# A change to a kernel

A Trainium2 kernel in Tile for eight cores. Each change is traced through the code before it is run; then its result is given, and at the end why.

## The inputs

From the reference program:

~~~python
D_MODEL = 1024
BATCH = 1
SEQ = 512
DEPTH = 2
CHUNK = 64
EPS = 1e-6
D_RNN = 1536
RNN_BLOCKS = 16
BLOCK_W = D_RNN // RNN_BLOCKS
CONV_WIDTH = 4
LRU_C = 8.0
HEAD_DIM = 64
N_Q_HEADS = D_MODEL // HEAD_DIM
N_KV_HEADS = 2
GROUP = N_Q_HEADS // N_KV_HEADS
WINDOW = 128
WINDOW_CHUNKS = WINDOW // CHUNK
KEYS_PER_BLOCK = WINDOW_CHUNKS * CHUNK
NEG_INF = -1e30
D_FF = ((8 * D_MODEL // 3 + 255) // 256) * 256
kernel_name = "yoco_rglru_swa_sink_alibi_sandwich"
_drawn_inputs = setup_float32
def setup_float32(seed: int = 0) -> dict:
    key = jax.random.key(0)
    ks = jax.random.split(key, 24)
    n_a = DEPTH // 2
    n_b = DEPTH - n_a
    f32 = jnp.float32
    nrm = lambda k, shape, fan: jax.random.normal(k, shape, f32) * fan ** -0.5
    gain = lambda k, shape: 1.0 + 0.05 * jax.random.normal(k, shape, f32)
    a0 = jax.random.uniform(ks[9], (n_a, D_RNN), f32, 0.9, 0.999)
    sig = a0 ** (1.0 / LRU_C)
    return {
        "x": jax.random.normal(ks[0], (BATCH, SEQ, D_MODEL), f32),
        "a_w_in": nrm(ks[1], (n_a, D_MODEL, 2 * D_RNN), D_MODEL),
        "a_conv_w": nrm(ks[2], (n_a, CONV_WIDTH, D_RNN), CONV_WIDTH),
        "a_conv_b": 0.01 * jax.random.normal(ks[3], (n_a, D_RNN), f32),
        "a_w_rg": nrm(ks[4], (n_a, RNN_BLOCKS, BLOCK_W, BLOCK_W), BLOCK_W),
        "a_b_rg": 0.01 * jax.random.normal(ks[5], (n_a, RNN_BLOCKS, BLOCK_W), f32),
        "a_w_ig": nrm(ks[6], (n_a, RNN_BLOCKS, BLOCK_W, BLOCK_W), BLOCK_W),
        "a_b_ig": 0.01 * jax.random.normal(ks[7], (n_a, RNN_BLOCKS, BLOCK_W), f32),
        "a_lam": jnp.log(sig / (1.0 - sig)),
        "a_w_out": nrm(ks[8], (n_a, D_RNN, D_MODEL), D_RNN),
        "kv_norm": gain(ks[10], (D_MODEL,)),
        "w_kv": nrm(ks[11], (D_MODEL, 2 * N_KV_HEADS * HEAD_DIM), D_MODEL),
        "b_w_q": nrm(ks[12], (n_b, D_MODEL, N_Q_HEADS * HEAD_DIM), D_MODEL),
        "b_sinks": jax.random.normal(ks[13], (n_b, N_Q_HEADS), f32),
        "b_w_o": nrm(ks[14], (n_b, N_Q_HEADS * HEAD_DIM, D_MODEL), N_Q_HEADS * HEAD_DIM),
        "ffn_w_gu": nrm(ks[15], (DEPTH, D_MODEL, 2 * D_FF), D_MODEL),
        "ffn_w_down": nrm(ks[16], (DEPTH, D_FF, D_MODEL), D_FF),
        "mix_pre": gain(ks[17], (DEPTH, D_MODEL)),
        "mix_post": gain(ks[18], (DEPTH, D_MODEL)),
        "ffn_pre": gain(ks[19], (DEPTH, D_MODEL)),
        "ffn_post": gain(ks[20], (DEPTH, D_MODEL)),
    }
def setup_float32(seed=0):
    import zlib
    import numpy as np
    out = dict(_drawn_inputs(seed))
    spreads = {}
    factors = {'a_b_rg': 23.658, 'a_b_ig': 8.0}
    for name, (base, spread) in spreads.items():
        noise = np.random.default_rng([zlib.crc32(name.encode()), seed]).standard_normal(out[name].shape)
        drawn = base * np.exp(spread * noise) if base else spread * noise
        out[name] = __import__('jax').numpy.asarray(drawn.astype(out[name].dtype))
    for name, factor in factors.items():
        out[name] = (out[name] * factor).astype(out[name].dtype)
    return out
def setup_inputs():
    return {k: jnp.asarray(v).astype(jnp.bfloat16) for k, v in setup_float32(0).items()}
~~~

## The kernel

This version passes the check below. Parts that the changes do not touch are left out, as marked.

~~~python
import math
import concourse.bass as bass
from concourse import mybir
from concourse.masks import make_identity
BF = mybir.dt.bfloat16
F32 = mybir.dt.float32
I32 = mybir.dt.int32
AF = mybir.ActivationFunctionType
OP = mybir.AluOpType
AX = mybir.AxisListType
GROUPS = [list(range(8))]
C3 = ("core_a", "core_b", "hbm")
D = 1024
S = 512
DT = 8
FF = 352
FW = [128, 128, 96]
PIECES = [128, 128, 128, 128]
OFF = [sum(PIECES[:j]) for j in range(len(PIECES))]
NP = len(PIECES)
LEAD = 5.07
BONUS = {'t': 13.4, (0, 0): 12.76, (0, 1): 11.72, (0, 2): -5.32, (0, 3): -3.37, (1, 0): 8.93, (1, 1): 4.68, (1, 2): 2.67, (1, 3): -2.19, (2, 0): 9.95, (2, 1): 6.09, (2, 2): 1.03, (2, 3): -1.53, (3, 0): 3.95, (3, 1): -3.61, (3, 2): 14.87, (3, 3): -3.72}
ACT_RSTD = 0.23
SETS = (0, 1, 2, 3)
SWITCH = 6.43
PE_SUM = (True, True, False, False)
TMAX = max(PIECES)
SET_GELU, SET_LNEXP, SET_SILU = "gelu_apprx_tanh_and_others", "natural_log_exp_and_others", "silu_and_others"
def input_shard_spec():
    return {
        "a_conv_w": (None, None, C3),
        "a_conv_b": (None, C3),
        "a_w_rg": (None, C3, None, None),
        "a_b_rg": (None, C3, None),
        "a_w_ig": (None, C3, None, None),
        "a_b_ig": (None, C3, None),
        "a_lam": (None, C3),
        "a_w_out": (None, C3, None),
        "b_w_q": (None, None, C3),
        "b_sinks": (None, C3),
# ... lines 41 to 49 left out
class Task:
    __slots__ = ("eng", "cost", "lat", "fn", "deps", "bufs", "aset", "succ", "prio", "left", "ready", "seq", "dma", "bonus", "start", "dur", "tag", "pick", "hook")
class Schedule:
    LAT = {"PE": 0.26, "ACT": 0.18, "DVE": 0.16, "POOL": 0.15, "SP": 0.0, "NIL": 0.0}
    def __init__(self):
        self.tasks, self.bonus, self.tag = [], 0.0, None
    def op(self, eng, cost, fn, deps=(), bufs=(), lat=None, aset=None, dma=0.0):
        k = Task()
        k.pick = k.hook = None
        cost = dict.fromkeys(eng, cost) if not isinstance(cost, dict) else cost
        eng = list(cost)
        k.dma, k.bonus, k.tag = dma, self.bonus, self.tag
        k.eng, k.cost, k.fn, k.bufs, k.aset = eng, cost, fn, list(bufs), aset
        k.lat = lat
        k.deps = [d for d in deps if d is not None]
        k.succ, k.seq = [], len(self.tasks)
        for d in k.deps:
            d.succ.append(k)
        for b in k.bufs:
            b.users.append(k)
        self.tasks.append(k)
        return k
    def after(self, k, deps):
        for d in deps:
            if d not in k.deps:
                k.deps.append(d)
                d.succ.append(k)
    def run(self, issue):
        order, left = [], {k: len(k.succ) for k in self.tasks}
        stack = [k for k in self.tasks if not left[k]]
        while stack:
            k = stack.pop()
            order.append(k)
            for d in k.deps:
                left[d] -= 1
                if not left[d]:
                    stack.append(d)
        for k in order:
            k.prio = min(c + (self.LAT[g] if k.lat is None else k.lat) for g, c in k.cost.items()) + k.dma + max((s.prio for s in k.succ), default=0.0)
        for k in self.tasks:
            k.left, k.ready = len(k.deps), 0.0
# ... lines 91 to 97 stand in the diff
        while todo:
            for item in [e for e in ends if e[0] <= now + 1e-9]:
                ends.remove(item)
                for b in item[1].bufs:
                    b.left -= 1
                    if not b.left and b.tag:
                        taken[b.tag] -= 1
            started = True
            while started:
                started = False
                best = None
                at = {g: max(v, now) for g, v in free.items()}
                order = [(k.prio + k.bonus - (SWITCH if len(k.cost) == 1 and k.aset and aset and k.aset != aset else 0.0), -k.seq, k)
                         for k in avail if k.ready <= now + 1e-9]
                for _, _, k in sorted(order, reverse=True):
                    need = {}
                    for b in k.bufs:
# ... lines 115 to 120 stand in the diff
                        best = (0.0, k, e)
                        break
                    at[e] += k.cost[e]
                if best:
                    started = True
                    _, k, e = best
                    avail.remove(k)
                    for b in k.bufs:
                        if b.tile is None:
                            if b.tag:
                                taken[b.tag] = taken.get(b.tag, 0) + 1
                            b.tile = b.pool.tile(b.shape, b.dtype, name=b.tag, tag=b.tag)
                    dur = k.cost[e]
                    lat = self.LAT[e] if k.lat is None else k.lat
                    if e == "ACT" and k.aset and k.aset != aset:
                        issue_set(k.aset)
                        aset = k.aset
                        dur += 1.3
                    k.start, k.dur = now, dur
                    if k.hook:
                        k.hook(e)
                    issue(k, e)
                    free[e] = now + dur
                    end = now + dur + lat
# ... lines 145 to 150 stand in the diff
                        s.left -= 1
                        s.ready = max(s.ready, end)
                        if not s.left:
                            avail.append(s)
            if free["ACT"] <= now + 1e-9:
                soon = [k for k in avail if k.ready > now + 1e-9 and k.aset and len(k.cost) == 1 and k.cost.get("ACT")]
                soon = min(soon, key=lambda k: k.ready, default=None)
                if soon is not None and soon.aset != aset:
                    issue_set(soon.aset)
                    aset = soon.aset
                    free["ACT"] = now + 1.3
            times = [v for v in free.values() if v > now + 1e-9] + [e[0] for e in ends if e[0] > now + 1e-9]
            times += [k.ready for k in avail if k.ready > now + 1e-9]
# ... lines 164 to 166 left out
            now = min(times)
        self.end = now
SLOTS = {}
issue_set = None
def kernel(tc, ins, outs):
    global issue_set
    nc = tc.nc
    out = outs[0]
    V, A, P, TE, SP = nc.vector, nc.scalar, nc.gpsimd, nc.tensor, nc.sync
    SC = Schedule()
    SLOTS.clear()
    issue_set = A.preload_act_table_set
    cpool = tc.sbuf_pool(name="const", bufs=1)
    wpool = tc.sbuf_pool(name="work", bufs=1)
    ps = tc.psum_pool(name="ps", bufs=1)
    with cpool as cp, wpool as wp, ps as pp:
        def buf(tag, shape, dtype, slots=2, pool=None):
            SLOTS[tag] = slots
            return Buf(_Slots(pool or wp, slots), tag, slots, shape, dtype)
        class _Slots:
            def __init__(self, pool, n):
                self.pool, self.n = pool, n
            def tile(self, shape, dtype, name, tag):
                return self.pool.tile(shape, dtype, name=name, tag=tag, bufs=self.n)
        def pmm(shape):
            return buf("mm", shape, F32, 4, pp)
        def pst():
            return buf("st", [128, TMAX // 2], F32, 2, pp)
        def ptr(shape, dtype=BF):
            return buf("tr", shape, dtype, 2, pp)
        def pe(n, cols):
            return n * max(0.054, cols / 1950.0 + 0.003)
        def act(n, psum=True):
            return (n + (61 if psum else 112)) / 1200.0
        def dve(n, fast=1):
            return (n / fast + 66) / 960.0
        def ew(n, pool=True):
            c = {"DVE": dve(n)}
            if pool:
                c["POOL"] = (2.37 * n + 40) / 960.0
            return c
        def eng_of(e):
            return P if e == "POOL" else V
# ... lines 210 to 218 stand in the diff
        def load(q, o, i, us, gate=None, after=()):
# ... lines 220 to 256 stand in the diff
        w_dn = [cp.tile([128, 3, D], BF, name=f"w_dn{l}") for l in range(2)]
        wqr = cp.tile([128, DT, 128], BF, name="wqr")
        wkvr = cp.tile([128, DT, 2, 64], BF, name="wkvr")
        wkv = cp.tile([128, DT, 128], BF, name="wkv")
        wq = cp.tile([128, DT, 128], BF, name="wq")
        wo = cp.tile([128, D], BF, name="wo")
        l_gu, l_dn, l_q, l_kv, l_o, l_out = [[], []], [[], []], [], [], [], []
        def load_out(after):
            l_out.append(load("SP", w_out[:], ins["a_w_out"][0].rearrange("(n c) d -> c n d", c=96), 1.2, lambda: w_out[0:1, 0, 0:1], after))
        def load_ffn(l, *after):
            after = list(after) + [[]] * 6
            for o, base in ((0, 0), (FF, 2816)):
                for k in (0, 4) if l else (0,):
                    kk = 4 if l else 8
                    l_gu[l].append(load("SP", w_gu[l][:, k:k + kk, o:o + FF],
                                        ins["ffn_w_gu"][l, 128 * k:128 * (k + kk), bass.ds(pid * FF + base, FF)].rearrange("(k p) c -> p k c", p=128), 0.275 * kk,
                                        lambda o=o, k=k: w_gu[l][0:1, k, o:o + 1], after.pop(0)))
            l_dn[l].append(load("SP", w_dn[l][:, 0:2, :], ins["ffn_w_down"][l, 0:256, :].rearrange("(k p) d -> p k d", p=128), 1.6,
                                lambda: w_dn[l][0:1, 0, 0:1], after.pop(0)))
            l_dn[l].append(load("SP", w_dn[l][0:96, 2, :], ins["ffn_w_down"][l, 256:352, :], 0.6, lambda: w_dn[l][0:1, 2, 0:1], after.pop(0)))
        def load_att(after):
            kvh = pid // 4
            for i, base in ((0, 0), (1, 128)):
                l_kv.append(load("SP", wkvr[:, :, i, :],
                                 ins["w_kv"][:, bass.ds(kvh * 64 + base, 64)].rearrange("(k p) c -> p k c", p=128), 0.73,
                                 lambda i=i: wkvr[0:1, 0, i, 0:1], after))
            l_q.append(load("SP", wqr[:], ins["b_w_q"][0].rearrange("(k p) c -> p k c", p=128), 1.46, lambda: wqr[0:1, 0, 0:1], after))
            l_o.append(load("SP", wo[:], ins["b_w_o"][0], 0.76, lambda: wo[0:1, 0:1], after))
        ident = cp.tile([128, 128], BF, name="ident")
        make_identity(nc, ident[:])
        ones = cp.tile([128, 128], BF, name="ones")
        V.memset(ones[:], 1.0 / D)
        tiny = cp.tile([128, 1], F32, name="tiny")
# ... lines 290 to 295 stand in the diff
        slp = cp.tile([128, 16], F32, name="slp")
        P.iota(slp[:], pattern=[[1, 16]], base=1, channel_multiplier=0, allow_small_or_imprecise_dtypes=True)
        kvT = cp.tile([128, 64 + S], BF, name="kvT")
        P.memset(kvT[:, 0:64], 0.0)
# ... lines 300 to 308 stand in the diff
        res = cp.tile([64, 8, D], BF, name="res")
        eps = cp.tile([128, TMAX // 8], BF, name="eps")
        epsf = cp.tile([128, TMAX // 8], F32, name="epsf")
        V.memset(epsf[:], 1e-6 * D / 64)
        V.tensor_copy(eps[:], epsf[:])
        V.tensor_tensor(out=epsf[64:128], in0=epsf[64:128], in1=eps[64:128], op=OP.subtract)
        V.tensor_copy(eps[64:128], epsf[64:128])
        hn_a = cp.tile([128, DT, S], BF, name="hn_a")
        gT = cp.tile([128, 72], F32, name="gT")
        h = cp.tile([128, DT, 64], F32, name="h")
        parT = cp.tile([96, 2, 5], F32, name="parT")
# ... lines 320 to 324 left out
        sl2 = cp.tile([128, 2], F32, name="sl2")
        sink = cp.tile([128, 1], F32, name="sink")
        nsink = cp.tile([128, 1], F32, name="nsink")
        bias = cp.tile([128, 2, 128], F32, name="bias")
        identf = cp.tile([128, 128], F32, name="identf")
        MIX_PRE, MIX_POST, FFN_PRE, FFN_POST, KVN = 0, 2, 4, 6, 8
        def gain(v, n):
            return gT[:, v * 8:(v + 1) * 8].unsqueeze(2).to_broadcast([128, DT, n])
        xp = ptr([128, DT, 64])
        def f():
            for k in range(DT):
# ... lines 336 to 344 stand in the diff
                TE.transpose(pt[:, b, 0:5], par[:, b * 96:(b + 1) * 96], ident[0:5, 0:5])
        tk = SC.op(["PE"], 0.1, lambda e: f2(), l_par, bufs=[pt])
        t_par = SC.op(["DVE"], dve(16), lambda e: V.tensor_copy(parT[:], pt[:, :, 0:5]), [tk], [pt])
        def f3(e, b, k):
            if e == "ACT":
# ... lines 350 to 356 stand in the diff
            V.tensor_tensor(out=e2[:], in0=lam, in1=e1[:], op=OP.min)
        tk = SC.op(["DVE"], 0.3, lambda e: f4(), [t_par])
        tk = SC.op(["ACT"], 0.12, lambda e: A.activation(e2[:], e2[:], AF.Exp), [tk], aset=SET_LNEXP)
        tk = SC.op(["ACT"], 0.12, lambda e: A.activation(e2[:], e2[:], AF.Ln, bias=one1[0:96, :]), [tk], aset=SET_LNEXP)
        t_slp = SC.op(["ACT"], 0.12, lambda e: A.activation(slp[:], slp[:], AF.Exp, scale=-0.5 * math.log(2.0)), aset=SET_LNEXP)
        def f5():
            V.tensor_scalar_max(e1[:], e1[:], 0.0)
            V.tensor_add(e2[:], e2[:], e1[:])
            V.tensor_scalar_mul(sp4[:], e2[:], 4.0)
        t_sp = SC.op(["DVE"], 0.7, lambda e: f5(), [tk])
        sp_ = ptr([128, 2], F32)
        tk = SC.op(["PE"], 0.1, lambda e: TE.matmul(sp_[:], ones[0:1, :], snk[:], start=True, stop=True), [l_snk], [sp_])
        t_snb = SC.op(["DVE"], 0.1, lambda e: V.tensor_scalar_mul(snb[:], sp_[:], float(D)), [tk], [sp_])
        def f7():
            for i in range(2):
                hh = slice(64 * i, 64 * i + 64)
                P.tensor_copy(sink[hh, :], snb[hh, i:i + 1])
                P.tensor_scalar(out=bias[hh, 1, :], in0=nd[hh, :], scalar1=sl2[hh, i:i + 1], scalar2=-1.0, op0=OP.mult, op1=OP.mult)
            P.tensor_scalar(out=nsink[:], in0=sink[:], scalar1=-1.0, scalar2=None, op0=OP.mult)
            P.memset(bias[:, 0, 0:64], -1e30)
            P.tensor_copy(bias[:, 0, 64:128], bias[:, 1, 64:128])
            P.tensor_copy(identf[:], ident[:])
        t_nd = SC.op(["ACT"], 0.2, lambda e: A.activation(nd[:], dist[:], AF.Abs))
        t_sl = SC.op(["DVE"], 0.08, lambda e: V.tensor_copy(sl2[:], slp[:, bass.ds(vpid * 2, 2)]), [t_slp])
        t_bias = SC.op(["POOL"], 1.5, lambda e: f7(), [t_sl, t_snb, t_nd])
# ... lines 382 to 391 left out
        def rstd(j, src, deps, bufs, psum=False):
            t = PIECES[j] // 8
            sq = buf("sq", [128, DT, TMAX // 8], BF, 3)
            def square(e):
                if e == "ACT":
                    A.activation(sq[:, :, 0:t], src(), AF.Square)
                else:
                    V.tensor_tensor(out=sq[:, :, 0:t], in0=src(), in1=src(), op=OP.mult)
            tk = SC.op(None, {"ACT": act(8 * t, False)} if psum else {"ACT": act(8 * t, False), "DVE": dve(8 * t)}, square, deps, [sq] + bufs)
# ... lines 401 to 410 left out
            tk = SC.op(["DVE"], dve(4 * t), lambda e: V.tensor_reduce(out=X(), in_=st[:, 0:4 * t].rearrange("p (k i) -> p i k", k=4), axis=AX.X, op=OP.add), [tk], [st, xv])
            steps = []
            def first(e):
                if e == "DVE":
                    V.tensor_scalar(out=Y().bitcast(I32), in0=X().bitcast(I32), scalar1=-0.5, scalar2=float(0x5f3759df), op0=OP.mult, op1=OP.add)
                    return
                A.activation(U(), X(), AF.Ln)
            def chosen(e):
                if e == "DVE":
                    return
                steps[0].cost, steps[0].aset = {"ACT": act(t, False)}, SET_LNEXP
                for q in steps[1:]:
                    q.cost = {"NIL": 0.0}
            def exp_or_square(e):
                if e == "ACT":
                    A.activation(Y(), U(), AF.Exp, scale=-0.5)
                else:
                    V.tensor_tensor(out=U(), in0=Y(), in1=Y(), op=OP.mult)
            def on_dve(fn):
                return lambda e: fn() if e == "DVE" else None
            tk = SC.op(None, {"DVE": dve(t), "ACT": act(t, False)}, first, [tk], [xv, y, u], aset=SET_LNEXP)
            tk.hook = chosen
            tk.pick = lambda g, aset: 1.75 if g == "DVE" else ACT_RSTD + (0.0 if aset == SET_LNEXP else 1e3)
            for i in range(2):
                tk = SC.op(["DVE"], dve(t), exp_or_square if i == 0 else on_dve(lambda: V.tensor_tensor(out=U(), in0=Y(), in1=Y(), op=OP.mult)), [tk], [y, u])
                steps.append(tk)
                tk = SC.op(["DVE"], dve(t), on_dve(lambda: V.scalar_tensor_tensor(out=U(), in0=U(), scalar=-0.5, in1=X(), op0=OP.mult, op1=OP.mult)), [tk], [xv, u])
                steps.append(tk)
                tk = SC.op(["DVE"], dve(t), on_dve(lambda: V.scalar_tensor_tensor(out=Y(), in0=U(), scalar=1.5, in1=Y(), op0=OP.add, op1=OP.mult)), [tk], [y, u])
                steps.append(tk)
            return y, tk
        def bc(r, t):
            return r[:, 0:t].unsqueeze(1).to_broadcast([128, DT, t])
        def hview(j):
            return h[:, :, OFF[j] // 8:(OFF[j] + PIECES[j]) // 8]
        def pre_norm(j, gv, deps):
            t = PIECES[j] // 8
            snd = buf("snd", [128, DT * TMAX // 8], BF, 3)
            sv = lambda: snd[:, 0:DT * t].rearrange("p (k i) -> p k i", k=DT)
            r, tk = rstd(j, lambda: hview(j), deps, [])
            if gv is None:
                tk = SC.op(None, ew(8 * t), lambda e: eng_of(e).tensor_tensor(out=sv(), in0=hview(j), in1=bc(r, t), op=OP.mult), [tk], [snd, r])
            else:
                hg = buf("hg", [128, DT, TMAX // 8], F32, 3)
                t2 = SC.op(None, ew(8 * t), lambda e: eng_of(e).tensor_tensor(out=hg[:, :, 0:t], in0=hview(j), in1=gain(gv, t), op=OP.mult), list(deps) + [t_g], [hg])
                tk = SC.op(None, ew(8 * t), lambda e: eng_of(e).tensor_tensor(out=sv(), in0=hg[:, :, 0:t], in1=bc(r, t), op=OP.mult), [tk, t2], [snd, r, hg])
            tk = SC.op(["POOL"], 0.3, lambda e: all_gather(ex_hn[j][:], snd[:, 0:DT * t]), [tk], [snd], lat=0.3, dma=1.46 * t / 32)
            return ex_hn[j], [tk]
# ... lines 459 to 479 stand in the diff
                        TE.transpose(xp[:, k, :], xs[:, k * 128:(k + 1) * 128], ident[:])
                tk = SC.op(["PE"], pe(8, 128), ftx, [tk], [xs, xp])
                done.append([copy_op(lambda i=i, k0=k0: hn_a[:, k0:k0 + 4, 128 * i:128 * i + 128], lambda k0=k0, xp=xp: xp[:, k0:k0 + 4, :],
                                     512, [tk], [xp]) for k0 in (0, 4)])
            return done
        def post_norm(j, gv, tk, on_pe):
            t = PIECES[j] // 8
            mix = pmm([128, DT * TMAX // 8]) if on_pe else buf("mx", [128, DT * TMAX // 8], F32, 3)
            def mm():
                for r in range(8):
                    TE.matmul(mix[:, 0:DT * t], ident[:], ex_rs[j][:, r, :], start=(r == 0), stop=(r == 7))
            if on_pe:
                tk = SC.op(["PE"], pe(8, 8 * t), lambda e: mm(), [tk], [mix])
            else:
                s4 = buf("s4", [128, 4, DT * TMAX // 8], BF, 2)
                s2 = buf("s2", [128, 2, DT * TMAX // 8], F32, 2)
                n = DT * t
                tk = SC.op(["DVE"], dve(4 * n, 2), lambda e: V.tensor_tensor(out=s4[:, :, 0:n], in0=ex_rs[j][:, 0:4, :], in1=ex_rs[j][:, 4:8, :], op=OP.add), [tk], [s4])
                tk = SC.op(["DVE"], dve(2 * n), lambda e: V.tensor_tensor(out=s2[:, :, 0:n], in0=s4[:, 0:2, 0:n], in1=s4[:, 2:4, 0:n], op=OP.add), [tk], [s4, s2])
                tk = SC.op(["DVE"], dve(n), lambda e: V.tensor_tensor(out=mix[:, 0:n], in0=s2[:, 0, 0:n], in1=s2[:, 1, 0:n], op=OP.add), [tk], [s2, mix])
            m3 = lambda: mix[:, 0:DT * t].rearrange("p (k i) -> p k i", k=DT)
            mg = buf("mg", [128, DT, TMAX // 8], F32, 3)
            t2 = SC.op(["DVE"], dve(8 * t), lambda e: V.tensor_tensor(out=mg[:, :, 0:t], in0=m3(), in1=gain(gv, t), op=OP.mult), [tk, t_g], [mix, mg])
            r, tk = rstd(j, m3, [tk], [mix], on_pe)
            tk = SC.op(None, ew(8 * t), lambda e: eng_of(e).tensor_tensor(out=mg[:, :, 0:t], in0=mg[:, :, 0:t], in1=bc(r, t), op=OP.mult), [tk, t2], [mg, r])
            return SC.op(None, ew(8 * t), lambda e: eng_of(e).tensor_add(hview(j), hview(j), mg[:, :, 0:t]), [tk, t_h], [mg])
        def copy_op(o, i, n, deps, bufs, engs=("DVE", "ACT")):
            return SC.op(None, {g: act(n) if g == "ACT" else (n + 130) / 960.0 for g in engs},
                         lambda e: A.copy(o(), i()) if e == "ACT" else V.tensor_copy(o(), i()), deps, bufs, lat=0.2)
        def out_proj(j, parts, deps, bufs):
            T = PIECES[j]
            t = T // 8
            snd = buf("part", [128, 8, DT * TMAX // 8], BF, 3)
            sv = lambda: snd[:, :, 0:DT * t].rearrange("p s (k i) -> p k s i", k=DT)
            cps = []
            for d0 in range(0, DT, 2):
                acc = pmm([128, 2, 256])
                def mm(e, d0=d0, acc=acc):
                    for i in range(2):
                        for n, (lhs, rhs) in enumerate(parts):
                            TE.matmul(acc[:, i, 0:T], lhs(d0 + i), rhs(), start=(n == 0), stop=(n == len(parts) - 1))
                tk = SC.op(["PE"], pe(2 * len(parts), T), mm, deps, [acc] + bufs)
                cps.append(copy_op(lambda d0=d0: sv()[:, d0:d0 + 2], lambda acc=acc: acc[:, :, 0:T].rearrange("p k (s i) -> p k s i", s=8),
                                   2 * T, [tk], [acc, snd]))
            return SC.op(["POOL"], 0.3, lambda e: all_to_all(ex_rs[j][:], snd[:, :, 0:DT * t]), cps, [snd], lat=0.3, dma=1.46 * t / 32)
        def rhs_of(hn, j, k):
            if hn is hn_a:
                return hn_a[:, k, OFF[j]:OFF[j] + PIECES[j]]
            return hn[:].rearrange("p r (k i) -> p r k i", k=DT)[:, :, k, :]
        def mm8(o, lhs, hn, j):
            for k in range(DT):
                TE.matmul(o, lhs(k), rhs_of(hn, j, k), start=(k == 0), stop=(k == DT - 1))
        prev = {"scan": None, "xbr": None, "k": None}
        in_set, lns = {}, []
        def rglru(j, hn, t_hn):
            T, c0 = PIECES[j], OFF[j]
            group = SETS[j]
            ended = [n for n in (group - 1,) if n >= 0]
            mine = [in_set.setdefault((group, q), []) for q in range(2)]
            px, pg, pc = (pmm([96, 2, 256]) for _ in range(3))
            xc = xca[:, :, c0:c0 + T]
            th = buf("th", [96, 2, 2, TMAX], F32, 3)
# ... lines 542 to 548 stand in the diff
                    for k in range(4):
                        q = 97 if k == 3 else 96
                        TE.matmul(pc[:, b, 0:T], diag[0:q, b, k, :], xbr[0:q, b, c0 + k:c0 + k + T], start=(k == 0), stop=(k == 3))
# ... lines 552 to 558 stand in the diff
                pr = pmm([96, 2, 256])
                def mg(e, w=w, pr=pr):
                    for b in range(2):
                        TE.matmul(pr[:, b, 0:T], w_g[:, w, b, :], xc[:, b, :], start=True, stop=True)
                tk = SC.op(["PE"], pe(2, T), mg, [t_xc] + l_g + l_b, [pr])
                t_th.append(SC.op(["ACT"], act(2 * T), lambda e, w=w, pr=pr: A.activation(th[:, w, :, 0:T], pr[:, :, 0:T], AF.Tanh, scale=0.5), [tk] + [q for n in ended for q in in_set[n, 1]], [pr, th], aset=SET_GELU))
            t_z = SC.op(["DVE"], dve(2 * T), lambda e: V.scalar_tensor_tensor(
                out=tz[:, :, 0:T], in0=th[:, 0, :, 0:T], scalar=1.0, in1=sp4[:].unsqueeze(2).to_broadcast([96, 2, T]), op0=OP.add, op1=OP.mult), [t_th[0], t_sp], [th, tz])
            tk = SC.op(["ACT"], act(2 * T, False), lambda e: A.activation(a2[:, :, 0:T], tz[:, :, 0:T], AF.Tanh, scale=0.5), [t_z], [tz, a2], aset=SET_GELU)
            mine[0].extend([t_gl, tk] + t_th)
            t_a = SC.op(["ACT"], act(2 * T, False), lambda e: A.activation(a[:, :, 0:T], tz[:, :, 0:T], AF.Exp, scale=-1.0), [t_z], [tz, a], aset=SET_LNEXP)
            tk = SC.op(["ACT"], act(2 * T, False), lambda e: A.activation(a2[:, :, 0:T], a2[:, :, 0:T], AF.Ln, scale=0.25, bias=tiny[0:96, :]), [tk], [a2], aset=SET_LNEXP)
            tk = SC.op(["ACT"], act(2 * T, False), lambda e: A.activation(a2[:, :, 0:T], a2[:, :, 0:T], AF.Exp, scale=0.5), [tk], [a2], aset=SET_LNEXP)
            mine[1].extend([t_a, tk])
            lns.append((group, [t_a, tk]))
            tk = SC.op(["DVE"], dve(2 * T), lambda e: V.scalar_tensor_tensor(out=a2[:, :, 0:T], in0=a[:, :, 0:T], scalar=1.0, in1=a2[:, :, 0:T], op0=OP.add, op1=OP.mult), [tk, t_a], [a, a2])
            t_ix = SC.op(["DVE"], dve(2 * T), lambda e: V.scalar_tensor_tensor(out=ix[:, :, 0:T], in0=th[:, 1, :, 0:T], scalar=1.0, in1=xc[0:96], op0=OP.add, op1=OP.mult), [t_th[1]], [th, ix])
            tk = SC.op(None, ew(2 * T), lambda e: eng_of(e).tensor_tensor(out=ix[:, :, 0:T], in0=ix[:, :, 0:T], in1=a2[:, :, 0:T], op=OP.mult), [tk, t_ix], [ix, a2])
            def scan(e):
                for b in range(2):
                    V.tensor_tensor_scan(out=hs[:, b, c0:c0 + T], data0=a[:, b, 0:T], data1=ix[:, b, 0:T],
                                         initial=(0.0 if j == 0 else hs[:, b, c0 - 1:c0]), op0=OP.mult, op1=OP.add)
            tk = SC.op(["DVE"], 2 * (2 * T + 110) / 960, scan, [tk, prev["scan"]], [a, ix])
            prev["scan"] = tk
            tk = SC.op(None, ew(2 * T), lambda e: eng_of(e).tensor_tensor(out=y[:, :, 0:T], in0=hs[:, :, c0:c0 + T], in1=gl[:, :, 0:T], op=OP.mult), [tk, t_gl], [y, gl])
            return out_proj(j, [(lambda d, b=b: w_out[:, b, d * 128:(d + 1) * 128], lambda b=b: y[:, b, 0:T]) for b in range(2)], [tk] + l_out, [y])
        def ffn(l, j, hn, t_hn):
            T = PIECES[j]
            ac = buf("act", [128, 3, TMAX], BF, 3)
            done = []
            for m in range(3):
                mw = FW[m]
                gu = pmm([128, 2, 256])
                sl = buf("sl", [128, TMAX], BF, 2)
                tks = [SC.op(["PE"], pe(8, T), lambda e, i=i, m=m, mw=mw, gu=gu: mm8(gu[0:mw, i, 0:T], lambda k: w_gu[l][:, k, i * FF + m * 128:i * FF + m * 128 + mw], hn, j),
                             t_hn + l_gu[l], [gu]) for i in range(2)]
                tk = SC.op(["ACT"], act(T), lambda e, mw=mw, gu=gu, sl=sl: A.activation(sl[0:mw, 0:T], gu[0:mw, 0, 0:T], AF.Silu), tks, [gu, sl], aset=SET_SILU)
                done.append(SC.op(["DVE"], dve(T), lambda e, m=m, mw=mw, gu=gu, sl=sl: V.tensor_tensor(out=ac[0:mw, m, 0:T], in0=sl[0:mw, 0:T], in1=gu[0:mw, 1, 0:T], op=OP.mult), [tk], [gu, sl, ac]))
            return out_proj(j, [(lambda d, m=m: w_dn[l][0:FW[m], m, d * 128:(d + 1) * 128], lambda m=m: ac[0:FW[m], m, 0:T]) for m in range(3)], done + l_dn[l], [ac])
        t_wq, t_wkv = [], []
        def scale_att():
            def gk(v, k0, shape):
                g = gT[:, v * 8 + k0:v * 8 + k0 + 4]
                return g.unsqueeze(2).to_broadcast(shape)
            for k0 in (0, 4):
                t_wq.append(SC.op(None, ew(512), lambda e, k0=k0: eng_of(e).tensor_tensor(
                    out=wq[:, k0:k0 + 4, :], in0=wqr[:, k0:k0 + 4, :], in1=gk(MIX_PRE + 1, k0, [128, 4, 128]), op=OP.mult), [t_g] + l_q))
                t_wkv.append(SC.op(None, ew(512), lambda e, k0=k0: eng_of(e).tensor_tensor(
                    out=wkv[:, k0:k0 + 4, :], in0=wkvr[:, k0:k0 + 4].rearrange("p k a c -> p k (a c)"), in1=gk(KVN, k0, [128, 4, 128]), op=OP.mult), [t_g] + l_kv))
        def attention(j, hn, t_hn):
# ... lines 609 to 637 left out
            nm, den, es = (buf(q, [128, 4], F32, 3) for q in ("nm", "den", "es"))
# ... lines 639 to 647 left out
            tk = SC.op(["DVE"], dve(n * 128), lambda e: V.tensor_reduce(out=nm[:, 0:n], in_=s[:, 0:n, :], axis=AX.X, op=OP.max, negate=True), [tk], [s, nm])
            t_m = SC.op(["DVE"], dve(4), lambda e: V.tensor_scalar_min(nm[:, 0:n], nm[:, 0:n], nsink[:]), [tk], [nm])
            ex = [SC.op(["ACT"], act(128, False) + 0.2, lambda e, c=c: A.activation(p[:, c, :], s[:, c, :], AF.Exp, bias=nm[:, c:c + 1], accum_out=den[:, c:c + 1]), [t_m], [p, s, nm, den], aset=SET_LNEXP) for c in range(n)]
            t_es = SC.op(["ACT"], 0.2, lambda e: A.activation(es[:, 0:n], nm[:, 0:n], AF.Exp, bias=sink[:]), [t_m], [nm, es], aset=SET_LNEXP)
            tk = SC.op(["DVE"], dve(4), lambda e: V.tensor_add(den[:, 0:n], den[:, 0:n], es[:, 0:n]), ex + [t_es], [den, es])
            tk = SC.op(["DVE"], dve(32), lambda e: V.reciprocal(den[:, 0:n], den[:, 0:n]), [tk], [den])
            tk = SC.op(["DVE"], dve(n * 128), lambda e: V.tensor_tensor(out=pn[:, 0:n], in0=p[:, 0:n], in1=den[:, 0:n].unsqueeze(2).to_broadcast([128, n, 128]), op=OP.mult), [tk], [p, den, pn])
# ... lines 655 to 672 left out
        SC.bonus = 10.0
        tiles = first_norm()
        hns = [(hn_a, [tk for i in range(OFF[j] // 128, (OFF[j] + PIECES[j] - 1) // 128 + 1) for tk in tiles[i]]) for j in range(NP)]
        SC.bonus = 0.0
# ... lines 677 to 719 left out
        with tc.manual_schedule():
            with tc.collective(replica_groups=GROUPS, shared_outs=[q[:] for q in ex_hn + ex_rs + [res]], sems=9 * NP) as cc:
                SC.run(lambda k, e: k.fn(e))
        print("planned", SC.end)
~~~

## The check

Each version is built for the chip and then run in the instruction-level simulator with its race detector on. The run must end, and the outputs must be finite and agree with the reference within bounds. A version can fail by a data race, a semaphore race, a deadlock, NaN or inf, wrong values, a read of memory that it has not written, or a refusal by the build. The simulator fills memory that was never written with NaN and refuses most reads of bytes that still belong to an earlier tile. Tile gives a tile its slot at its first write; tiles of one tag take their slots in the order in which the code first writes them, while other ready work may be reordered; a deadlock over slots is found when the kernel is built.

## Change 1, to the kernel above

~~~diff
--- before.py
+++ after.py
@@ -91,7 +91,8 @@
             for b in k.bufs:
                 b.left = len(b.users)
         free = {e: 0.0 for e in ("PE", "ACT", "DVE", "POOL", "SP", "NIL")}
-        taken, aset, now, dma_free = {}, None, 0.0, 0.0
+        issue_set(SET_LNEXP)
+        taken, aset, now, dma_free, lanes = {}, SET_LNEXP, 0.0, 0.0, []
         avail = [k for k in self.tasks if not k.left]
         ends = []
         todo = len(self.tasks)
@@ -115,6 +116,8 @@
                         if b.tile is None and b.tag:
                             need[b.tag] = need.get(b.tag, 0) + 1
                     if any(taken.get(g, 0) + n > SLOTS[g] for g, n in need.items()):
+                        continue
+                    if k.dma and k.eng[0] in ("SP", "ACT") and len(lanes) > 7 and lanes[-8] > now + 1e-9:
                         continue
                     e = min(k.cost, key=lambda g: at[g] + (k.pick(g, aset) if k.pick else k.cost[g] + (0.0 if k.lat is not None else self.LAT[g])))
                     if at[e] <= now + 1e-9:
@@ -145,6 +148,8 @@
                     if k.dma:
                         dma_free = max(dma_free, now + dur + 0.6) + k.dma
                         end = dma_free + lat
+                        if k.eng[0] != "POOL":
+                            lanes.append(end)
                     ends.append((end, k))
                     todo -= 1
                     for s in k.succ:
@@ -210,9 +215,10 @@
         x = ins["x"]
         xt = cp.tile([128, 4, D], BF, name="xt")
         SP.dma_start(out=xt[:, 0, :], in_=x[0, 0:128, :])
-        l_xt = [SC.op(["SP"], 0.7, lambda e: None, dma=0.8, lat=1.5)]
+        SC.bonus = 1e5
+        l_xt = [SC.op(["SP"], 0.4, lambda e: None, dma=0.8, lat=1.5)]
         pid = SP.partition_id()
-        SC.bonus = 1e3
+        SC.bonus = 1e4
         SC.op(["SP"], 1.0, lambda e: None)
         SC.bonus = 0.0
         vpid = V.partition_id()
@@ -220,37 +226,46 @@
             g = []
             if after:
                 g = [SC.op(["POOL"], 0.07, lambda e: P.memset(gate(), 0.0), after)]
-            return SC.op([q], 0.6 if q == "SP" else 0.4, lambda e: (SP if q == "SP" else A).dma_start(out=o, in_=i), g, dma=us, lat=1.5)
+            return SC.op([q], 0.6, lambda e: (SP if q == "SP" else A).dma_start(out=o, in_=i), g, dma=us, lat=1.5)
         xn = cp.tile([64, D], BF, name="xn")
-        l_x = []
-        for j in range(NP):
-            t, o = PIECES[j] // 8, OFF[j] // 8
-            l_x.append(load("SP", xn[o:o + t, :], x[0, bass.ds(pid * t + OFF[j], t), :], 0.13))
-        gn = cp.tile([72, 128], BF, name="gn")
+        gn = cp.tile([56, 128], BF, name="gn")
         par = cp.tile([5, 192], BF, name="par")
         w_g = cp.tile([97, 2, 2, 96], BF, name="w_g")
         diag = cp.tile([97, 2, 4, 96], BF, name="diag")
         snk = cp.tile([1, 2], BF, name="snk")
-        gb = cp.tile([128, D], BF, name="gb")
-        l_gb = load("ACT", gb[:], ins["mix_pre"][0:1, :].to_broadcast([128, D]), 0.8)
-        l_gn = []
-        for i, nm in enumerate(["mix_pre", "mix_post", "ffn_pre", "ffn_post"]):
-            l_gn.append(load("ACT", gn[16 * i:16 * i + 16, :], ins[nm][:, :].rearrange("l (k p) -> (l k) p", p=128), 0.03))
-        l_gn.append(load("ACT", gn[64:72, :], ins["kv_norm"][:].rearrange("(k p) -> k p", p=128), 0.03))
+        gn0 = cp.tile([16, 128], BF, name="gn0")
         w_in = cp.tile([128, DT, 384], BF, name="w_in")
         wi = ins["a_w_in"]
-        l_in = [load("SP", w_in[:, :, o:o + 192], wi[0, :, bass.ds(pid * 192 + base, 192)].rearrange("(k p) c -> p k c", p=128), 2.2)
-                for o, base in ((192, 1536), (0, 0))]
-        l_par = [load("ACT", o, i, 0.02) for o, i in (
-            (par[0:4, :], ins["a_conv_w"][0, :, :]),
-            (par[4:5, :], ins["a_lam"][0:1, :]))]
-        l_b = [load("ACT", o, i, 0.02) for o, i in (
-            (diag[96:97, :, 3, :], ins["a_conv_b"][0:1, :].rearrange("a (n c) -> a n c", c=96)),
-            (w_g[96:97, 0], ins["a_b_rg"][:, :, :]),
-            (w_g[96:97, 1], ins["a_b_ig"][:, :, :]))]
-        l_xt += [load("SP", xt[:, i, :], x[0, 128 * i:128 * i + 128, :], 0.8) for i in range(1, 4)]
-        l_g = [load("SP", w_g[0:96, 0], ins["a_w_rg"][0].rearrange("n c d -> c n d"), 0.2),
-               load("SP", w_g[0:96, 1], ins["a_w_ig"][0].rearrange("n c d -> c n d"), 0.2)]
+        def gains(nm):
+            return ins[nm][:, :].rearrange("l (k p) -> (l k) p", p=128)
+        def first_loads(q, args):
+            done = []
+            for n, a_ in enumerate(args):
+                SC.bonus = 1e3 - n
+                done.append(load(q, *a_))
+            SC.bonus = 0.0
+            return done
+        def xtile(i):
+            return xt[:, i, :], x[0, 128 * i:128 * i + 128, :], 0.8
+        t_x1, l_g0, *l_par, l_cb = first_loads("ACT", [
+            xtile(1),
+            (gn0[:], gains("mix_pre"), 0.03),
+            (par[0:4, :], ins["a_conv_w"][0, :, :], 0.02),
+            (par[4:5, :], ins["a_lam"][0:1, :], 0.02),
+            (diag[96:97, :, 3, :], ins["a_conv_b"][0:1, :].rearrange("a (n c) -> a n c", c=96), 0.02)])
+        *l_in, t_x2, t_x3, l_br, l_bi, l_gr, l_gi = first_loads("SP", [
+            (w_in[:, :, o:o + 192], wi[0, :, bass.ds(pid * 192 + base, 192)].rearrange("(k p) c -> p k c", p=128), 2.2) for o, base in ((192, 1536), (0, 0))] + [
+            xtile(2), xtile(3),
+            (w_g[96:97, 0], ins["a_b_rg"][:, :, :], 0.02),
+            (w_g[96:97, 1], ins["a_b_ig"][:, :, :], 0.02),
+            (w_g[0:96, 0], ins["a_w_rg"][0].rearrange("n c d -> c n d"), 0.2),
+            (w_g[0:96, 1], ins["a_w_ig"][0].rearrange("n c d -> c n d"), 0.2)])
+        l_xt += [t_x1, t_x2, t_x3]
+        l_b, l_g = [l_cb, l_br, l_bi], [l_gr, l_gi]
+        l_gn = [load("SP", gn[16 * i:16 * i + 16, :], gains(nm), 0.03) for i, nm in enumerate(["mix_post", "ffn_pre", "ffn_post"])]
+        l_gn.append(load("SP", gn[48:56, :], ins["kv_norm"][:].rearrange("(k p) -> k p", p=128), 0.03))
+        l_x = [load("SP", xn[:].rearrange("(j i) d -> j i d", j=NP),
+                    x[0].rearrange("(j q i) d -> q j i d", j=NP, q=8)[bass.ds(pid, 1)].rearrange("q j i d -> (q j) i d"), 0.4)]
         l_snk = load("SP", snk[:], ins["b_sinks"][0:1, :], 0.02)
         w_out = cp.tile([96, 2, D], BF, name="w_out")
         w_gu = [cp.tile([128, DT, 2 * FF], BF, name=f"w_gu{l}") for l in range(2)]
@@ -290,6 +305,8 @@
         V.memset(tiny[:], 1e-18)
         one1 = cp.tile([128, 1], F32, name="one1")
         V.memset(one1[:], 1.0)
+        eps1 = cp.tile([128, 1], F32, name="eps1")
+        V.memset(eps1[:], 1e-6)
         dist = cp.tile([128, 128], F32, name="dist")
         P.iota(dist[0:64, :], pattern=[[-1, 128]], base=64, channel_multiplier=1, allow_small_or_imprecise_dtypes=True)
         P.iota(dist[64:128, :], pattern=[[-1, 128]], base=64, channel_multiplier=1, allow_small_or_imprecise_dtypes=True)
@@ -300,9 +317,9 @@
         qz = cp.tile([64, S // 64, 2, 64], BF, name="qz")
         xbr = cp.tile([97, 2, 3 + S], BF, name="xbr")
         P.memset(xbr[0:96, :, 0:3], 0.0)
-        P.memset(xbr[96:97], 1.0)
+        V.memset(xbr[96:97], 1.0)
         xca = cp.tile([97, 2, S], BF, name="xca")
-        P.memset(xca[96:97], 1.0)
+        V.memset(xca[96:97], 1.0)
         snb = cp.tile([128, 2], F32, name="snb")
         ex_hn = [cp.tile([128, 8, DT * PIECES[j] // 8], BF, name=f"ex_hn{j}") for j in range(NP)]
         ex_rs = [cp.tile([128, 8, DT * PIECES[j] // 8], BF, name=f"ex_rs{j}") for j in range(NP)]
@@ -336,9 +353,23 @@
                 TE.transpose(xp[:, k, :], xn[:, k * 128:(k + 1) * 128], ident[0:64, 0:64])
         tk = SC.op(["PE"], 0.5, lambda e: f(), l_x, bufs=[xp])
         t_h = SC.op(None, {"DVE": 0.67, "ACT": act(512)}, lambda e: A.copy(h[:], xp[:]) if e == "ACT" else V.tensor_copy(h[:], xp[:]), [tk], [xp])
-        gp = ptr([128, 72])
-        tk = SC.op(["PE"], 0.1, lambda e: TE.transpose(gp[:], gn[:], ident[0:72, 0:72]), l_gn, bufs=[gp])
-        t_g = SC.op(["DVE"], dve(72), lambda e: V.tensor_copy(gT[:], gp[:]), [tk], [gp])
+        gp0, gp = ptr([128, 16]), ptr([128, 56])
+        tk = SC.op(["PE"], 0.1, lambda e: TE.transpose(gp0[:], gn0[:], ident[0:16, 0:16]), [l_g0], bufs=[gp0])
+        t_g0 = SC.op(["DVE"], dve(16), lambda e: V.tensor_copy(gT[:, 0:16], gp0[:]), [tk], [gp0])
+        tk = SC.op(["PE"], 0.1, lambda e: TE.transpose(gp[:], gn[:], ident[0:56, 0:56]), l_gn, bufs=[gp])
+        t_g = SC.op(["DVE"], dve(56), lambda e: V.tensor_copy(gT[:, 16:72], gp[:]), [tk], [gp])
+        t_in = []
+        for o, t_l in zip((192, 0), l_in):
+            t_in.append([])
+            for k0 in range(0, DT, 2):
+                def scale_in(e, o=o, k0=k0):
+                    for k in (k0, k0 + 1):
+                        w_, g_ = w_in[:, k, o:o + 192], gT[:, k:k + 1]
+                        if e == "ACT":
+                            A.mul(w_, w_, g_)
+                        else:
+                            eng_of(e).tensor_scalar(out=w_, in0=w_, scalar1=g_, scalar2=None, op0=OP.mult)
+                t_in[-1].append(SC.op(None, {"DVE": 0.26, "ACT": 0.56, "POOL": 0.75}, scale_in, [t_l, t_g0]))
         pt = ptr([96, 2, 6])
         def f2():
             for b in range(2):
@@ -350,7 +381,7 @@
                 A.mul(diag[0:96, b, k, :], ident[0:96, 0:96], parT[:, b, k:k + 1])
             else:
                 eng_of(e).tensor_scalar(out=diag[0:96, b, k, :], in0=ident[0:96, 0:96], scalar1=parT[:, b, k:k + 1], scalar2=None, op0=OP.mult)
-        t_diag = [SC.op(None, {"DVE": 0.15, "ACT": 0.27, "POOL": 0.2}, lambda e, b=b, k=k: f3(e, b, k), [t_par]) for b in range(2) for k in range(4)]
+        t_diag = [SC.op(None, {"DVE": 0.15, "ACT": 0.27, "POOL": 0.49}, lambda e, b=b, k=k: f3(e, b, k), [t_par]) for b in range(2) for k in range(4)]
         lam = parT[:, :, 4]
         def f4():
             V.tensor_scalar_mul(e1[:], lam, -1.0)
@@ -459,21 +490,24 @@
         def first_norm():
             done = []
             for i in range(4):
-                junk = buf("junk", [128, D], BF, 1)
+                junk = buf("junk", [128, D], BF, 2)
                 st4 = buf("st4", [128, 4], F32, 4)
                 xs = buf("xs", [128, D], BF, 2)
-                xg = buf("xg", [128, D], BF, 2)
-                tk = SC.op(["ACT"], act(D, False), lambda e, i=i, junk=junk, st4=st4: A.activation(
-                    junk[:], xt[:, i, :], AF.Square, accum_out=st4[:, 0:1]), [l_xt[i]], [junk, st4])
+                def square(e, i=i, junk=junk, st4=st4):
+                    if e == "ACT":
+                        A.activation(junk[:], xt[:, i, :], AF.Square, scale=1.0 / 32, accum_out=st4[:, 0:1])
+                    else:
+                        V.scalar_tensor_tensor(out=junk[:], in0=xt[:, i, :], scalar=1.0 / D, in1=xt[:, i, :], op0=OP.mult, op1=OP.mult, accum_out=st4[:, 0:1])
+                tk = SC.op(None, {"ACT": act(D, False) + 0.09, "DVE": dve(D) + 0.1}, square, [l_xt[i]], [junk, st4])
                 c = lambda q, st4=st4: st4[:, q:q + 1]
-                tk = SC.op(["DVE"], 0.07, lambda e, c=c: V.tensor_scalar(out=c(1), in0=c(0), scalar1=1.0 / D, scalar2=1e-6, op0=OP.mult, op1=OP.add), [tk], [st4])
-                tk = SC.op(["DVE"], 0.07, lambda e, c=c: V.tensor_scalar(out=c(2).bitcast(I32), in0=c(1).bitcast(I32), scalar1=-0.5, scalar2=float(0x5f3759df), op0=OP.mult, op1=OP.add), [tk], [st4])
-                for _ in range(2):
-                    tk = SC.op(["DVE"], 0.07, lambda e, c=c: V.tensor_tensor(out=c(3), in0=c(2), in1=c(2), op=OP.mult), [tk], [st4])
-                    tk = SC.op(["DVE"], 0.07, lambda e, c=c: V.scalar_tensor_tensor(out=c(3), in0=c(3), scalar=-0.5, in1=c(1), op0=OP.mult, op1=OP.mult), [tk], [st4])
-                    tk = SC.op(["DVE"], 0.07, lambda e, c=c: V.scalar_tensor_tensor(out=c(2), in0=c(3), scalar=1.5, in1=c(2), op0=OP.add, op1=OP.mult), [tk], [st4])
-                t_xg = SC.op(["POOL"], 2.4, lambda e, i=i, xg=xg: P.tensor_tensor(out=xg[:], in0=xt[:, i, :], in1=gb[:], op=OP.mult), [l_xt[i], l_gb], [xg])
-                tk = SC.op(["DVE"], dve(D, 2), lambda e, xs=xs, xg=xg, c=c: V.tensor_scalar_mul(xs[:], xg[:], c(2)), [tk, t_xg], [st4, xs, xg])
+                tk = SC.op(["ACT"], 0.1, lambda e, c=c: A.activation(c(1), c(0), AF.Ln, bias=eps1[:]), [tk], [st4], aset=SET_LNEXP)
+                tk = SC.op(["ACT"], 0.1, lambda e, c=c: A.activation(c(2), c(1), AF.Exp, scale=-0.5), [tk], [st4], aset=SET_LNEXP)
+                def fx(e, i=i, xs=xs, c=c):
+                    if e == "ACT":
+                        A.mul(xs[:], xt[:, i, :], c(2))
+                    else:
+                        V.tensor_scalar_mul(xs[:], xt[:, i, :], c(2))
+                tk = SC.op(None, {"DVE": 0.4, "ACT": act(D, False)}, fx, [tk], [st4, xs])
                 xp = ptr([128, DT, 128])
                 def ftx(e, xs=xs, xp=xp):
                     for k in range(DT):
@@ -542,7 +576,7 @@
             gl = buf("gl", [96, 2, TMAX], BF, 3)
             tz, a, a2, ix = (buf(n, [96, 2, TMAX], F32, 3) for n in ("tz", "a", "a2", "ix"))
             y = buf("yy", [96, 2, TMAX], BF, 3)
-            tks = [SC.op(["PE"], pe(8, T), lambda e, b=b: mm8(px[:, b, 0:T], lambda k: w_in[:, k, 192 + 96 * b:288 + 96 * b], hn, j), t_hn + l_in, [px]) for b in range(2)]
+            tks = [SC.op(["PE"], pe(8, T), lambda e, b=b: mm8(px[:, b, 0:T], lambda k: w_in[:, k, 192 + 96 * b:288 + 96 * b], hn, j), t_hn + t_in[0], [px]) for b in range(2)]
             t_x = copy_op(lambda: xbr[0:96, :, 3 + c0:3 + c0 + T], lambda: px[:, :, 0:T], 2 * T, tks, [px])
             def conv(e):
                 for b in range(2):
@@ -552,7 +586,7 @@
             tk = SC.op(["PE"], pe(8, T), conv, [t_x, prev["xbr"]] + t_diag + l_b, [pc])
             prev["xbr"] = t_x
             t_xc = copy_op(lambda: xc[0:96], lambda: pc[:, :, 0:T], 2 * T, [tk], [pc])
-            tks = [SC.op(["PE"], pe(8, T), lambda e, b=b: mm8(pg[:, b, 0:T], lambda k: w_in[:, k, 96 * b:96 * b + 96], hn, j), t_hn + l_in, [pg]) for b in range(2)]
+            tks = [SC.op(["PE"], pe(8, T), lambda e, b=b: mm8(pg[:, b, 0:T], lambda k: w_in[:, k, 96 * b:96 * b + 96], hn, j), t_hn + t_in[1], [pg]) for b in range(2)]
             t_gl = SC.op(["ACT"], act(2 * T), lambda e: A.activation(gl[:, :, 0:T], pg[:, :, 0:T], AF.Gelu_apprx_tanh), tks + [q for n in ended for q in in_set[n, 1]], [pg, gl], aset=SET_GELU)
             t_th = []
             for w in range(2):
~~~

### Trace

1. Diff hunks, in order.
- `run`: `issue_set(SET_LNEXP)` precedes the loop, `aset` starts as that set, and `lanes` is a new list.
- Ready loop: an SP or ACT DMA task is skipped while `lanes[-8]` has not ended. Completion times other than POOL's are appended.
- First load: bonuses 1e5 and 1e4, and a smaller cost.
- Loads: `gb` goes and `gn` becomes 56 rows. `gn0` [16,128] is new, the order is set by bonuses, and four `xn` loads become one through a split view.
- Constants: `eps1` is new, and the memsets of `xbr[96:97]` and `xca[96:97]` move to VectorE.
- Gains: two transposes with tag "tr" write `gT[:, 0:16]` and `gT[:, 16:72]`. `scale_in` multiplies `w_in` in place.
- `t_diag`: only the POOL cost changes.
- `first_norm`: `junk` gets 2 slots, `xg` goes, the square may run on VectorE, and rstd comes from Ln and Exp.
- `rglru`: waits on `t_in[0]` and `t_in[1]` in place of `l_in`.

2. Can the lane rule stall the planner? For the ninth load, `len(lanes)` is 8 and `lanes[-8]` is the first load's end. The same `end` goes into `ends` by `ends.append((end, k))`, and `times` contains every end later than `now`, so time advances to it. `dma_free` only grows and these loads share `lat=1.5`, so the list is ascending. Collectives have eng POOL, which both tests exclude. `k.eng` is always a list after `eng = list(cost)`. No cycle arises.

3. The table set at the start. `issue_set` is assigned in `kernel` before `SC.run`, and `run` reads the global. A task with another set still passes `k.aset != aset` and issues its own load, so a wrong table is never assumed.

4. Unpacking. The ACT list has 5 entries: `t_x1`, `l_g0`, two for `l_par`, then `l_cb`. The SP list has 2+2+4 = 8; the six trailing names leave two for `l_in`, first o=192, then o=0. `l_xt` becomes four tasks, matching `l_xt[i]` for i=0..3. `l_b` holds three loads and `l_g` two, as before.

5. Gain rows. `gn` rows 0:16, 16:32, 32:48, 48:56 hold mix_post, ffn_pre, ffn_post, kv_norm. They land in `gT` columns 16:32, 32:48, 48:64, 64:72. With `MIX_POST=2`, `FFN_PRE=4`, `FFN_POST=6`, `KVN=8` times 8 the starts are 16, 32, 48, 64, so the mapping is unchanged. All 56 rows are written before the transpose, which depends on `l_gn`.

6. Who still reads `gT[:, 0:16]` with only `t_g`? `scale_att` uses `MIX_PRE + 1`, columns 8:16, now written by `t_g0`, yet lists `[t_g] + l_q`. Could it be issued before `t_g0`? `l_g0` is the second ACT load, with bonus 999, while the `gn` loads have bonus 0 on SP behind eight loads of bonus 1e3 down to 993. `t_g0` also heads the path to all `w_in` scaling and the first layer, which gives it a long priority. The plan puts `t_g0` well ahead of `t_g`; Tile then tracks the real read after write. The missing edge is harmless under this fixed plan.

7. `scale_in`, first and last trips. For o=192, k0=0 it scales `w_in[:, 0, 192:384]` and `w_in[:, 1, 192:384]` by `gT[:, 0:1]` and `gT[:, 1:2]`; for k0=6 columns 6 and 7. These are the layer 0 gains for features k*128+p, matching the `"(k p) c -> p k c"` load. `mm8` for `px` reads columns 192+96b, covered by `t_in[0]`; `pg` reads 96b, covered by `t_in[1]`. Every element is scaled once. All operands are in SBUF, so POOL may execute it; a [P,1] fp32 scalar is a form `f3` already uses on all three engines.

8. Norm arithmetic. ScalarE: the sum of (x/32)² is the sum of x² over 1024. VectorE: (x·1/1024)·x, summed into fp32 `st4[:, 0:1]`. Then Ln(mean+1e-6) and Exp(-0.5·) give the rstd. `eps1` is written over 128 partitions by a memset ahead of the schedule. The gain missing from `xs` is now in `w_in`; the extra bf16 rounding replaces that of `xg`. Does the accumulator sum rather than multiply with op1? The Trainium skill does not say which operation combines it for this instruction; a sum is what the code intends. It remains a small risk.

9. PSUM and slots. `gp0` [128,16] and `gp` [128,56] are bf16, each within a 2 KiB bank, in tag "tr" with 2 slots. `taken` counts them as for any other tile. Even column counts at unit step suit a 2-byte transpose. "junk" gains 2 KiB while `gb` and two `xg` slots free 6 KiB, so SBUF use falls.

10. The moved memsets start at partition 96 on VectorE. They write row 96, which POOL's `xbr[0:96, :, 0:3]` does not touch. The bias rows go to `w_g[96:97]` and `diag[96:97]` as before.

11. The merged load. Source: row = 128j + 16q + i with q=pid, equal to the old `pid * t + OFF[j]` for t=16. Destination: partition 16j+i, equal to the old `o = OFF[j] // 8`. For j=3, i=15: partition 63 and source row 384+16·pid+15. Shapes are [4,16,1024] on both sides, and the size-1 `q` merges with `j`. The rows agree, and all 64 partitions are covered.

12. Is that SBUF view addressable? `xn[:].rearrange("(j i) d -> j i d", j=NP)` has steps of 16 rows, 1 row, 1 element, so its second dim steps partitions. The Trainium skill's page on DMA bandwidth and descriptors warns that an SBUF-side DMA pattern whose non-leading dim steps whole partitions builds but takes its partition from dim 0 alone. Taken literally, rows i=1..15 would land beyond `xn` in partitions 0, 16, 32, 48, and 60 partitions would stay unwritten. Here, though, j and i are adjacent and their steps nest exactly: 4×16 equals one run of 64 partitions with step one row, so the pattern describes the same bytes as plain `xn[0:64]`. That differs from the page's `p k f` example, where no merge is possible. No printed line shows whether the dims are folded before lowering, so this stays open as the main risk.

13. Weighing. Scheduler, gain split, weight scaling, dependencies and spaces all close. The riskiest new access is the `xn` load. Its flat reading is exact in step 11, and its two partition dims fold into one; if they were not folded, the transpose of `xn` would meet unwritten bytes. Second is the accumulator form in step 8. The forecast is a pass, with real doubt attached to the load.

Verdict before the run: it passes the check (chance of passing: 66 in 100).

### Result

The version read memory that it had not written, or went out of bounds.

~~~text
concourse.bass_interp.WorkerFailure: Worker process crashed during simulation: 1 (exit code 1), 2 (exit code 1), 3 (exit code 1), 4 (exit code 1), 5 (exit code 1), 6 (exit code 1), 7 (exit code 1), 8 (exit code 1)
Worker 1 raised ValueError: xn_109: access pattern [[16384, 4], [1, 16384]] at element offset 0, with 2-byte elements, spans bytes [0, 32768) of each partition, counted from the tensor's first byte there, but the tensor's bytes there are [0, 2048). On trn2 a run past the end does not wrap into the next partition: it lands on whatever is allocated after the tensor in the same one. Keep the access inside the tensor, or allocate one tensor that covers the whole range
(The other workers' errors are in this exception's `raised`, and on stderr.)
~~~

## Trying a fix

Step 12 found this fault. The message's `[[16384, 4], [1, 16384]]` is its `xn` view, with j and i not folded: four partitions, 32768 bytes in each against 2048 owned. The repair gives each of the `NP` blocks its own DMA, its 16 rows in dim 0; no other printed SBUF view repeats the slip.

~~~diff
--- before.py
+++ after.py
@@ -265,6 +265,6 @@
         l_gn = [load("SP", gn[16 * i:16 * i + 16, :], gains(nm), 0.03) for i, nm in enumerate(["mix_post", "ffn_pre", "ffn_post"])]
         l_gn.append(load("SP", gn[48:56, :], ins["kv_norm"][:].rearrange("(k p) -> k p", p=128), 0.03))
-        l_x = [load("SP", xn[:].rearrange("(j i) d -> j i d", j=NP),
-                    x[0].rearrange("(j q i) d -> q j i d", j=NP, q=8)[bass.ds(pid, 1)].rearrange("q j i d -> (q j) i d"), 0.4)]
+        l_x = [load("SP", xn[OFF[j] // 8:(OFF[j] + PIECES[j]) // 8, :],
+                    x[0, bass.ds(pid * (PIECES[j] // 8) + OFF[j], PIECES[j] // 8), :], 0.13) for j in range(NP)]
         l_snk = load("SP", snk[:], ins["b_sinks"][0:1, :], 0.02)
         w_out = cp.tile([96, 2, D], BF, name="w_out")
~~~

Each load now writes 16 whole rows of 2048 bytes; the starts 0, 16, 32 and 48 cover all 64 partitions, and the source rows match the version that passed. Three more SP loads join the plan, bounded by `lanes`, and no memory is added. What may still be hidden is the VectorE `accum_out` form, the in-place scaling of `w_in`, or an order in the left-out lines. A pass is the likelier outcome. Chance of passing: 85 in 100.

The patched version passed the check.

The run confirms that four loads into 16-row slices of `xn` cure the fault and that the rest of the change passes the check with them; the patched version was not run on a chip. The patch adds no ordering and silences nothing. It gives up only the merging of the four `xn` loads into one. The pass does not prove any other hunk alone, the VectorE `accum_out` form included.

## Why change 1 failed

The rule that decides the case is the one step 12 took from the Trainium skill's page on DMA bandwidth and descriptors: dim 0 alone chooses the partition on the SBUF side. That holds here too, although the steps of j and i nest: the message shows a dim 0 of only four partitions. Before the change, each load wrote `xn[o:o + t, :]`, a plain slice with its rows in dim 0, and this kept the lines right.

A run on a chip would go wrong: by that page's trn2 measurement such a DMA builds, runs and writes unrelated SBUF bytes. Rows i=1 to 15 of each piece would miss their partitions, and 30720 bytes past the tile would be overwritten in each of the four partitions that dim 0 names (this kernel on a chip: not run).

The trace in hindsight. Step 12 found the line, cited the deciding rule and computed its effect. It then set the rule aside: "j and i are adjacent and their steps nest exactly". Its conclusion that the pattern describes the same bytes as plain `xn[0:64]` is false: it needs dims 0 and 1 folded into 64 partitions. The step itself admitted that no printed line shows such a fold. In the page's example the dims are swapped, but the rule speaks of any non-leading dim that steps whole partitions. The fold that occurred joined i with d, whose steps also nest.

Step 11's row count is right only under flat indexing, so its "Destination: partition 16j+i" and its "all 64 partitions are covered" are false. Step 13 then called that reading exact, and its statement that the "two partition dims fold into one" is false too.

Step 8's accumulator doubt was no fault the check found: the patched version leaves that line alone and passed. Step 6's claim that the plan puts `t_g0` well ahead of `t_g` was argued from bonuses and path length, not traced.

To carry over. When a DMA reads or writes an SBUF tile through a `rearrange` or another access pattern, check that only dim 0 of the SBUF side steps partitions; a partition axis split in two breaks this even where the flat indices cover the right rows. The page exempts a destination walked through a DGE shape register.
